# A change to a kernel

A Trainium2 kernel in Tile for eight cores. Each change is traced through the code before it is run; then its result is given, and at the end why.

## The inputs

From the reference program:

~~~python
D_MODEL = 1024
BATCH = 1
SEQ = 128
DEPTH = 2
DEC_BATCH = 1
DEC_SEQ = 1024
PAST_LEN = 128
GRID_W = 64
HEAD_DIM = 64
N_ATT_HEADS = 4
ATT_WIDTH = N_ATT_HEADS * 2 * HEAD_DIM
N_FOURIER_GROUPS = 4
FOURIER_GROUP_DIM = 64
FOURIER_WIDTH = N_FOURIER_GROUPS * FOURIER_GROUP_DIM
N_GMLP_HEADS = 4
GMLP_HEAD_DIM = 64
GMLP_WIDTH = N_GMLP_HEADS * GMLP_HEAD_DIM
CHUNK = 128
MIX_WIDTH = ATT_WIDTH + FOURIER_WIDTH + GMLP_WIDTH
IN_WIDTH = 4 * ATT_WIDTH + 2 * FOURIER_WIDTH + 3 * GMLP_WIDTH
ROPE_THETA = 10000.0
DEEPNORM_ALPHA = (2.0 * DEPTH) ** 0.25
DEEPNORM_BETA = (8.0 * DEPTH) ** -0.25
LN_EPS = 1e-5
RMS_EPS = 1e-5
BLOCK_Q = 128
kernel_name = 'hybrid_diffattn_fnet_gmlp_flow_step'
_drawn_inputs = setup_float32
def setup_float32(seed: int = 0) -> dict:
    key = jax.random.key(0)
    ks = jax.random.split(key, 20)
    f32 = jnp.float32
    def nrm(k, shape, s):
        return jax.random.normal(k, shape, f32) * s
    return {
        'x_prompt': nrm(ks[0], (BATCH, SEQ, D_MODEL), 1.0),
        'x_sample': nrm(ks[1], (DEC_BATCH, DEC_SEQ, D_MODEL), 1.0),
        'c': nrm(ks[2], (DEC_BATCH, D_MODEL), 1.0),
        'cache_k': nrm(ks[3], (DEC_BATCH, DEPTH, N_ATT_HEADS, PAST_LEN, 2 * HEAD_DIM), 1.0),
        'cache_v': nrm(ks[4], (DEC_BATCH, DEPTH, N_ATT_HEADS, PAST_LEN, 2 * HEAD_DIM), 1.0),
        'c_ctx': nrm(ks[5], (D_MODEL,), 1.0),
        'w_ada': nrm(ks[6], (DEPTH, D_MODEL, 3 * D_MODEL), D_MODEL ** -0.5),
        'b_ada': nrm(ks[7], (DEPTH, 3 * D_MODEL), 0.02),
        'w_in': nrm(ks[8], (DEPTH, D_MODEL, IN_WIDTH), D_MODEL ** -0.5),
        'w_out': nrm(ks[9], (DEPTH, MIX_WIDTH, D_MODEL), DEEPNORM_BETA * MIX_WIDTH ** -0.5),
        'lam_q1': nrm(ks[10], (DEPTH, HEAD_DIM), 0.1),
        'lam_k1': nrm(ks[11], (DEPTH, HEAD_DIM), 0.1),
        'lam_q2': nrm(ks[12], (DEPTH, HEAD_DIM), 0.1),
        'lam_k2': nrm(ks[13], (DEPTH, HEAD_DIM), 0.1),
        'subln_w': 1.0 + nrm(ks[14], (DEPTH, 2 * HEAD_DIM), 0.02),
        'fourier_w': nrm(ks[15], (DEPTH, N_FOURIER_GROUPS, FOURIER_GROUP_DIM, FOURIER_GROUP_DIM), FOURIER_GROUP_DIM ** -0.5),
        'gmlp_ws': nrm(ks[16], (DEPTH, N_GMLP_HEADS, CHUNK, CHUNK), CHUNK ** -0.5),
        'gmlp_bs': nrm(ks[17], (DEPTH, N_GMLP_HEADS, CHUNK), 0.02),
        'ln_g': 1.0 + nrm(ks[18], (DEPTH, D_MODEL), 0.02),
        'ln_b': nrm(ks[19], (DEPTH, D_MODEL), 0.02),
    }
def setup_float32(seed=0):
    import zlib
    import numpy as np
    out = dict(_drawn_inputs(seed))
    spreads = {}
    factors = {'cache_k': 6.319,
     'cache_v': 5.984,
     'lam_q1': 8.0,
     'lam_k1': 8.0,
     'lam_q2': 5.034,
     'lam_k2': 4.164,
     'subln_w': 8.0,
     'gmlp_bs': 8.0}
    for name, (base, spread) in spreads.items():
        noise = np.random.default_rng([zlib.crc32(name.encode()), seed]).standard_normal(out[name].shape)
        drawn = base * np.exp(spread * noise) if base else spread * noise
        out[name] = __import__('jax').numpy.asarray(drawn.astype(out[name].dtype))
    for name, factor in factors.items():
        out[name] = (out[name] * factor).astype(out[name].dtype)
    return out
def setup_inputs():
    return {k: jnp.asarray(v).astype(jnp.bfloat16) for k, v in setup_float32(0).items()}
~~~

## The kernel

This version passes the check below. Parts that the changes do not touch are left out, as marked.

~~~python
import math
import numpy as np
import ml_dtypes
import concourse.bass as bass
from concourse import mybir
from concourse.replica_groups import get_cc_xor_peer_info
BF = mybir.dt.bfloat16
F32 = mybir.dt.float32
I32 = mybir.dt.int32
ALU = mybir.AluOpType
ACTF = mybir.ActivationFunctionType
AX = mybir.AxisListType
G8 = [list(range(8))]
SH = ("core_a", "core_b", "hbm")
R = 144
ALPHA = 4.0 ** 0.25
EPS = 1e-5
def input_shard_spec():
    return {
        "x_prompt": (None, SH, None),
        "x_sample": (None, SH, None),
        "w_ada": (None, None, SH),
        "b_ada": (None, SH),
    }
# ... lines 25 to 35 left out
    per = np.zeros((8, 128, 288 + 2048), np.float64)
# ... lines 37 to 56 left out
def op(bank=None, after=(), since=None, cols=None, **alts):
    if "P" in alts and cols is None:
        cols = alts["P"] * 2400.0
    return bank, after, since, alts, cols
class Streams:
    LAT = 0.17
    TICK = 3.4133
    GROUPS = {"S0": ("S00", "S01", "S02"), "S1": ("S10", "S11", "S12")}
    def __init__(self, make):
        self.make = make
        self.reset()
    def reset(self, phase=0.0, prio={}):
        self.t = dict.fromkeys("PAVG", 0.0)
        self.ev = {}
        self.streams = []
        self.cur = 0.0
        self.owner = {}
        self.prio = prio
        self.phase = phase
        self.cols = {-1: 3100.0, -2: 3100.0}
        self.bank = dict.fromkeys(("z0", "z1") + self.GROUPS["S0"] + self.GROUPS["S1"], 0.0)
    def speed(self, t):
        k = int((t + self.phase) // self.TICK)
        if self.cols.get(k - 1, 0.0) < 3100.0:
            return 0.5
        return 0.8125 if self.cols.get(k - 2, 0.0) >= 3100.0 else 1.0
    def count(self, b, d, n):
        k = int((b + self.phase) // self.TICK)
        while n > 0:
            f = min(1.0, ((k + 1) * self.TICK - self.phase - b) / d) if d > 0 else 1.0
            self.cols[k] = self.cols.get(k, 0.0) + n * f
            n -= n * f
            d -= (k + 1) * self.TICK - self.phase - b
            b = (k + 1) * self.TICK - self.phase
            k += 1
            if d <= 1e-9:
                break
    def spawn(self, gen, name):
        r = next(gen, None)
        if r is not None:
            self.streams.append([gen, self.prio.get(name, 0.0), self.cur, r, name])
    def done(self, name):
        self.ev[name] = self.cur
    def free(self, tile):
        for k in self.owner.pop(id(tile))[0]:
            self.bank[k] = self.cur
    def start(self, ready, after, since):
        ts = [self.ev.get(a) if not isinstance(a, float) else a for a in after]
        return None if None in ts else max([ready if since is None else since] + ts)
    def find(self, kind, t0):
        if kind == "S":
            c = [(max(self.bank[k] for k in ks), ks) for ks in self.GROUPS.values() if all(self.bank[k] is not None for k in ks)]
            return min(c, default=None)
        c = [(max(self.bank[k], t0), (k,)) for k in ("z0", "z1") if self.bank[k] is not None]
        want = [self.start(r[2], r[3][1], r[3][2]) for r in self.streams if r[3][0] == "S"]
        if all(w is None or w > t0 + 2.5 for w in want):
            c += [(max(t, t0), (k,)) for k, t in self.bank.items() if k[0] == "S" and t is not None]
        return min(c, default=None)
# ... lines 115 to 153 left out
def kernel(tc, ins, outs):
    nc = tc.nc
    V, S, T, P, Y = nc.vector, nc.scalar, nc.tensor, nc.gpsimd, nc.sync
# ... lines 157 to 159 left out
    with tc.sbuf_pool(name="w", bufs=1) as W, tc.sbuf_pool(name="a", bufs=1) as A, \
            tc.sbuf_pool(name="t", bufs=1) as B, tc.psum_pool(name="ps", bufs=2) as PS:
        turn = [0, 0]
        OFF = {"S0": 0, "S1": 3, "z0": 6, "z1": 7}
        def bank(tag):
            n = OFF[tag[:2]] + (int(tag[2]) if len(tag) == 3 else 0)
            return PS.tile([128, 1536 if tag in ("S0", "S1") else 512], F32, tag=tag, name=tag, bufs=1, offset=2048 * n)[:]
        def shaped(a, shape, dt=F32):
            n = math.prod(shape[1:])
            a = (a if dt == F32 else a.bitcast(dt))[0:shape[0], 0:n]
            if len(shape) == 3:
                return a.rearrange("p (a b) -> p a b", a=shape[1])
            if len(shape) == 4:
                return a.rearrange("p (a b c) -> p a b c", a=shape[1], b=shape[2])
            return a
        def zt(shape=None, dt=F32):
            turn[0] ^= 1
            return shaped(bank("z%d" % turn[0]), shape or [128, 512], dt)
        def st():
            turn[1] ^= 1
            return bank("S%d" % turn[1])
        Q = Streams(bank)
        ET = mybir.EngineType
        with tc.manual_schedule(engines={ET.PE, ET.Activation, ET.DVE, ET.SP}):
            DEPTH = 3
            chain = []
            def dep(a, b, why):
                tc.add_manual_dep(a.ins, b.ins.name, mybir.DependencyInfo(mybir.DependencyClass.Sync, mybir.DependencyReason.DATA), reason=why)
            def ld(out, in_, after=None):
                i = Y.dma_start(out=out, in_=in_)
                if len(chain) >= DEPTH:
                    dep(i, chain[-DEPTH], "bounded load queue")
                if after is not None:
                    dep(i, after, "load order")
                chain.append(i)
            vr = A.tile([22, 128], BF, name="vr")
# ... lines 196 to 199 left out
            com = W.tile([128, 512], BF, name="com")
            Y.dma_start(out=com[:], in_=d_common[:, :])
            wada = [W.tile([128, 8, 384], BF, name=f"wada{l}", tag="wada") for l in range(2)]
            def load_wada(l, raw=False):
                (Y.dma_start if raw else ld)(out=wada[l][:], in_=ins["w_ada"][l].rearrange("(k p) c -> p k c", p=128))
            xr = B.tile([128, 1024], BF, name="xr", tag="xr", bufs=2)
            xc0 = A.tile([16, 1024], BF, name="xc0")
            Y.dma_start(out=xc0[:], in_=ins["x_prompt"][0])
            Y.dma_start(out=xr[:], in_=ins["x_sample"][0])
            load_wada(0, True)
            win = [{}, {}]
            def load_win(l, name, c0, n, after=None):
                if name in "kvqg" and len(name) == 1:
                    pair = "kv" if name in "kv" else "qg"
                    if pair not in win[l]:
                        win[l][pair] = W.tile([128, 8, 1024], BF, name=f"w{pair}{l}", tag=f"w{pair}")
                    o = 512 * pair.index(name)
                    t = win[l][pair][:, :, o:o + 512]
                else:
                    t = W.tile([128, 8, n], BF, name=f"w{name}{l}", tag=f"w{name}")[:]
                src = ins["w_in"][l, :, c0:c0 + n].rearrange("(k p) c -> p k c", p=128)
                for k in range(0, 8, 8 * 256 // n):
                    ld(t[:, k:k + 2048 // n, :], src[:, k:k + 2048 // n, :], after)
                win[l][name] = t
            def load_wout(l):
                t = W.tile([128, 8, 1024], BF, name=f"wout{l}", tag="wout")
                src = ins["w_out"][l].rearrange("(k p) c -> p k c", p=128)
                for k in (4, 6, 0, 2):
                    ld(t[:, k:k + 2, :], src[:, k:k + 2, :])
                win[l]["out"] = t
            load_win(0, "k", 512, 512)
            pid = Y.partition_id()
            per = W.tile([128, 288 + 2048], BF, name="per")
# ... lines 233 to 237 left out
            onesk = W.tile([128, 128], BF, name="onesk")
            V.memset(onesk[:], 1.0 / 1024)
            ones1 = W.tile([128, 128], BF, name="ones1")
            V.memset(ones1[:], 1.0)
            epsT = W.tile([128, 1], F32, name="epsT")
            V.memset(epsT[:], EPS)
            def warm(n):
                z = zt()
                for _ in range(n):
                    T.matmul(z[:], onesk[:], wz[:], start=True, stop=True)
            wz = W.tile([128, 512], BF, name="wz")
            V.memset(wz[:], 0.0)
            warm(8)
            def rsqrt(out, v, eps):
                S.activation(out, v, ACTF.Ln, bias=eps)
                S.activation(out, out, ACTF.Exp, scale=-0.5)
            def rstd_rows(src, name):
                p = src.shape[0]
                bs = B.tile([p, 2, 6], F32, tag=name + "_b", name=name + "b")
                for i in range(2):
                    V.bn_stats(bs[:, i, :], src[:, 512 * i:512 * i + 512])
                mv = B.tile([p, 2], F32, tag=name + "_m", name=name + "m")
                V.bn_aggr(mv[:], bs[:].rearrange("p a b -> p (a b)"))
                rs = B.tile([p, 1], F32, tag=name + "_r", name=name + "_r")
                rsqrt(rs[:], mv[:, 1:2], epsT[0:p, 0:1])
                return mv[:, 0:1], rs[:, 0:1]
            def norm_rows(src, st=None):
                m, rs = st or rstd_rows(src, "ln" + str(src.shape[0]))
                n = B.tile([src.shape[0], 1024], BF, tag="nrm" + str(src.shape[0]), name="nrm")
                V.tensor_scalar(n[:], src, m, rs, ALU.subtract, ALU.mult)
                return n
            def bl(t, n):
                return t.unsqueeze(2).to_broadcast([t.shape[0], t.shape[1], n])
            def bm(t, n):
                return t.unsqueeze(1).to_broadcast([t.shape[0], n, t.shape[1]])
            def norm_cols(src, out):
                sq = B.tile([128, 8, 16], BF, tag="csq", name="csq")
                hi = B.tile([128, 8, 16], BF, tag="chi", name="chi")
# ... lines 276 to 283 left out
                m = B.tile([128, 2, 16], F32, tag="cm", name="cm")
                S.copy(m[:], ps[:])
                yield
                v_ = B.tile([128, 16], F32, tag="cv_", name="cv_")
                P.tensor_tensor(v_[:], m[:, 0, :], m[:, 0, :], ALU.mult)
                P.tensor_tensor(v_[:], m[:, 1, :], v_[:], ALU.subtract)
                rs = B.tile([128, 16], F32, tag="crs", name="crs")
                rsqrt(rs[:], v_[:], epsT[:, 0:1])
                yield
                t = B.tile([128, 8, 16], F32, tag="ct", name="ct")
# ... lines 294 to 299 left out
            cT = A.tile([128, 22], F32, name="cT")
            V.tensor_copy(cT[:], cT_ps[:])
            ce = A.tile([128, 16], F32, name="ce")
# ... lines 303 to 306 left out
            sc = A.tile([128, 2, 8], BF, name="sc")
            V.tensor_mul(sc[:].rearrange("p a b -> p (a b)"), cT[:, 0:16], ce[:])
            def mod_mine(l):
                mp = zt([128, 3, 2])
                for t in range(3):
                    for k in range(8):
                        T.matmul(mp[:, t, :], wada[l][:, k, t * 128:(t + 1) * 128], sc[:, :, k], start=(k == 0), stop=(k == 7))
                mm = A.tile([128, 3, 2], F32, name=f"mm{l}")
                return mm, V.tensor_add(mm[:], mp[:], cT[:, 16 + 3 * l:19 + 3 * l].unsqueeze(2).to_broadcast([128, 3, 2]))
            def gather(dst, src, stream, pattern="R p f -> S p R f"):
                with tc.collective(replica_groups=G8, shared_outs=[dst], sems=1, stream=stream) as cc:
                    (recv,) = cc.sems
                    cc.remote_dma_broadcast_einops(dst, src, remote_sem=recv, repeat=pattern)
                    cc.wait_inc(recv, 16, acquire=[dst])
            modg = [A.tile([128, 8, 6], F32, name=f"modg{l}") for l in range(2)]
# ... lines 322 to 328 left out
            xc = B.tile([128, 8, 16], F32, tag="xc", name="xc", bufs=2)
# ... lines 330 to 333 left out
            nc0 = B.tile([128, 8, 16], F32, tag="ct", name="ct")
            V.tensor_copy(nc0[:], xcn_[:])
            def turned(n):
                zz = [shaped(bank("S0%d" % i), [128, 8, 128], BF) for i in range(2)]
                for k in range(8):
                    T.transpose(zz[k % 2][:, k // 2, :], n[:, k * 128:(k + 1) * 128], ident)
                return zz
# ... lines 341 to 347 left out
            v2 = A.tile([34, 128], BF, name="v2")
# ... lines 349 to 351 left out
            lamt = A.tile([2, 4, 64], BF, name="lamt")
            for i, n in enumerate(["lam_q1", "lam_k1", "lam_q2", "lam_k2"]):
                P.dma_start(out=lamt[:, i, :], in_=ins[n][:, :])
            ck = A.tile([128, 2, 4, 128], BF, name="ck")
            cv = W.tile([128, 2, 4, 128], BF, name="cv")
            gw = A.tile([128, 2, 4, 128], BF, name="gw")
            wf = A.tile([128, 2, 2, 128], BF, name="wf")
            V.memset(wf[:], 0.0)
            bsT = W.tile([128, 2, 2, R], BF, name="bsT")
            bsf = A.tile([128, 2, 2, 128], BF, name="bsf")
            def load_cache(l):
                ld(out=ck[:, l], in_=ins["cache_k"][0, l].rearrange("h k d -> k h d"))
                ld(out=cv[:, l], in_=ins["cache_v"][0, l].rearrange("h k d -> k h d"))
            load_cache(0)
            def load_small(l):
                ld(out=gw[:, l], in_=ins["gmlp_ws"][l].rearrange("h p q -> p h q"))
                for half in range(2):
                    ld(
                        out=wf[half * 64:half * 64 + 64, l, :, half * 64:half * 64 + 64],
                        in_=ins["fourier_w"][l].rearrange("(p h) m e -> h m p e", h=2)[half])
                    ld(
                        out=bsf[half * 64:half * 64 + 64, l, :, :],
                        in_=ins["gmlp_bs"][l].rearrange("(p h) q -> h p q", h=2)[half].unsqueeze(0).to_broadcast([64, 2, 128]))
            def load_lnp(l):
                g_ = W.tile([128, 1024], BF, name=f"gR{l}", tag="gR")
                b_ = W.tile([128, 1024], BF, name=f"bR{l}", tag="bR")
                ld(out=g_[:], in_=ins["ln_g"][l:l + 1, :].to_broadcast([128, 1024]))
                ld(out=b_[:], in_=ins["ln_b"][l:l + 1, :].to_broadcast([128, 1024]))
                return g_, b_
            RL = (("f", 2048), ("m", 2816), ("gf", 2304), ("u", 2560), ("gm", 3072))
            v2T = A.tile([128, 34], F32, name="v2T")
            nlam = W.tile([128, 2], F32, name="nlam")
            subs = W.tile([128, 2], F32, name="subs")
            lam_init = [0.8 - 0.6 * math.exp(-0.3 * l) for l in range(2)]
            ckT = W.tile([128, 2, 4, 128], BF, name="ckT")
            wsT = W.tile([128, 2, 4, 128], BF, name="wsT")
            wsTo = W.tile([128, 2, 4, 16], BF, name="wsTo")
            cw = W.tile([128, 2, 2, 2, 128], BF, name="cw")
            pidp = S.partition_id()
            TIMES = [dict(wk=0., wv=2., wq=5.3, ckl=6.7, v2=3., wf=8.7, wm=10.3, wgf=15.2, wu=16.8, wgm=21.6, wg=24.8, per=28.1, small=32.4,
                          wout=38.6, wada1=43., ck1=49.),
                     dict(wk=0., wv=0., wq=0., wf=0., wm=0., ck0=0., par=0., per=0., small=0., wout=0., wgf=0., wu=0., wgm=0., wg=0.)]
            PRIO = [dict(context=-2.41, context_kv=-2.33, f_proj=-3.0, flip0=-2.57, flip1=-2.36, flip2=-2.39, flip3=-3.0, fourier=-2.39, gate0=-2.39, gate2=-1.75, gate4=-2.36, gate6=-2.0, gateNone=-2.58, gate_row=-2.39, gmlp=-2.38, k_proj=-4.0, k_send=-4.0, keep_warm=0.05, keys0=-3.0, params0=-2.71, params_b=-2.39, prep_keys=-1.56, prep_next=0.0, q_proj=-3.61, scores0=-2.75, scores1=-2.39, scores2=-2.39, scores3=-2.1, split_rows=-2.39, tail=-2.38, v_proj=-1.8, values0=-2.34, values1=-2.39, values2=-2.38, values3=-2.39),
                    dict(context=-0.48, context_kv=-0.41, f_proj=-3.19, flip0=-1.15, flip1=-0.48, flip2=-1.18, flip3=-0.9, fourier=-0.48, gate0=-0.23, gate2=-0.48, gate4=-0.45, gate6=-0.48, gateNone=0.0, gate_row=-0.34, gmlp=-0.48, k_proj=-4.0, k_send=-4.0, keep_warm=0.6, params_b=-0.73, q_proj=-3.5, scores0=-0.48, scores1=-0.48, scores2=-0.48, scores3=-0.48, split_rows=-0.49, tail=-0.34, v_proj=-1.86, values0=-0.48, values1=-0.6, values2=-0.48, values3=-0.63)]
            def trans4(src, dst, copy=None):
                pp = zt([128, 4, 128], BF)
                for h in range(4):
                    T.transpose(pp[:, h, :], src[:, h, :], ident)
                (copy or V.tensor_copy)(dst, pp[:])
            qcp = W.tile([128, 4, 32], BF, name="qcp")
            V.memset(qcp[:], 0.0)
            idL = W.tile([128, 2, 128], BF, name="idL")
            qp = W.tile([128, 2, 4, 128], BF, name="qp")
            V.memset(qp[:], 0.0)
            for l in range(2):
# ... lines 407 to 409 left out
                s1 = B.tile([128, 8, 2], F32, tag="s1", name="s1")
                V.tensor_scalar_add(s1[:], mg[:, 8:16, :], 1.0)
                hT = B.tile([128, 8, R], BF, tag="hT", name="hT")
# ... lines 413 to 422 left out
                def proj(ps_ap, wt, col):
                    for k in range(8):
                        T.matmul(ps_ap, wt[:, k, col:col + 128], hT[:, k, :], start=(k == 0), stop=(k == 7))
                def rowproj(ps_ap, wt, c0, n):
                    for k in range(8):
                        T.matmul(ps_ap, hT[:, k, 0:128], wt[:, k, c0:c0 + n], start=(k == 0), stop=(k == 7))
                def ctxproj(ps_ap, wt, col):
                    for k in range(8):
                        T.matmul(ps_ap, wt[:, k, col:col + 128], hT[:, k, 128:R], start=(k == 0), stop=(k == 7))
                def two(s, i):
                    return s[:, 512 * i:512 * i + 288].rearrange("p (a b) -> p a b", a=2)
                Q.reset((.5, 0.)[l], PRIO[l])
                pk = B.tile([128, 576], BF, tag="pk", name="pk")
                pv = B.tile([128, 576], BF, tag="pv", name="pv")
                pf = B.tile([128, 320], BF, tag="pf", name="pf")
                vm = B.tile([128, 8, 64], BF, tag="vm", name="vm")
                ksb = B.tile([128, 4, R], BF, tag="ksb", name="ksb")
                t1 = B.tile([128, 4, 128], BF, tag="rk1", name="rk1")
                t2 = B.tile([128, 4, 128], BF, tag="rk2", name="rk2")
                qsb = B.tile([128, 4, R], BF, tag="qsb", name="qsb")
                q1 = B.tile([128, 4, 128], F32, tag="rq1", name="rq1")
                q2 = B.tile([128, 4, 128], F32, tag="rq2", name="rq2")
                kall = W.tile([128, 8, 576], BF, name="kall", tag="kall")
                vall = W.tile([128, 8, 576], BF, name="vall", tag="vall")
                fall = W.tile([128, 8, 320], BF, name="fall", tag="fall")
                def k_proj(i):
# ... lines 449 to 467 left out
                    V.tensor_add(pk[:, 256 * i:256 * i + 256].rearrange("p (a b) -> p a b", a=2), t1[:, sl], t2[:, sl])
                    Q.done(("k", i))
                def k_send():
                    yield op(A=.15, after=[("k", 0), ("k", 1)])
                    S.copy(pk[:, 512:576].rearrange("p (a b) -> p a b", a=4), ksb[:, :, 128:R])
                    gather(kall[:], pk[:], "k")
                    Q.ev["kall"] = Q.cur + (8., 6.)[l]
                def q_proj(i):
                    z_ = yield op("z", P=1.0, after=["wq"])
                    z = shaped(z_, [128, 2, R])
                    sl = slice(2 * i, 2 * i + 2)
                    for j in range(2):
                        proj(z[:, j, :], w["q"], (2 * i + j) * 128)
                    t0 = Q.cur
                    yield op(A=.3)
                    S.activation(qsb[:, sl, :], z, ACTF.Copy, scale=0.125)
                    sw_ = yield op("z", P=.12)
                    sw = shaped(sw_, [128, 2, 128])
                    T.matmul(sw, perm, qsb[:, sl, 0:128], start=True, stop=True)
                    ts = Q.cur
                    yield op(since=t0, V=.34)
                    V.scalar_tensor_tensor(q1[:, sl, :], z[:, :, 0:128], 0.125, bm(cosT, 2), ALU.mult, ALU.mult)
                    Q.free(z_)
                    yield op(since=ts, V=.34)
                    V.tensor_mul(q2[:, sl], sw, bm(sinT, 2))
                    Q.free(sw_)
                    t0 = Q.cur
                    for m in range(2):
                        ms = slice(64 * m, 64 * m + 64)
                        e = yield op(since=t0, V=.34)
                        EG[e].tensor_tensor(qp[ms, m, sl], q1[ms, sl], q2[ms, sl], ALU.add)
                    Q.done(("q", i))
                def v_proj():
# ... lines 501 to 509 left out
                    yield op(V=.13)
                    V.tensor_copy(pv[:, 512:576], z2[:, 0:64])
                    Q.free(z2)
                    gather(vall[:], pv[:], "v")
                    Q.ev["vall"] = Q.cur + (10., 6.)[l]
                def f_proj():
                    z = yield op("z", P=1.8, after=["wf", "wm"])
                    rowproj(z[:, 0:256], w["f"], 0, 256)
                    rowproj(z[:, 256:512], w["m"], 0, 256)
                    t0 = Q.cur
                    z2 = yield op("z", P=.45, cols=512.)
                    for t in range(4):
                        wt = w["f"] if t < 2 else w["m"]
                        ctxproj(z2[:, 16 * t:16 * t + 16], wt, (t % 2) * 128)
                    yield op(since=t0, A=.27)
                    S.copy(pf[:, 0:256], z[:, 0:256])
                    yield op(V=.13)
                    V.tensor_copy(pf[:, 256:320], z2[:, 0:64])
                    Q.free(z2)
                    gather(fall[:], pf[:], "f")
                    Q.ev["fall"] = Q.cur + (10., 7.)[l]
                    yield op(A=.27)
                    S.copy(vm[:, 0:4, :].rearrange("p a b -> p (a b)"), z[:, 256:512])
                    Q.free(z)
                    Q.done("fvm")
                def params0():
                    z_ = yield op("z", P=.06, cols=34., after=["v2"])
                    v2p = shaped(z_, [128, 34], BF)
                    T.transpose(v2p, v2[:], ident[0:34, 0:34])
# ... lines 539 to 542 left out
                    ones2 = A.tile([2, 128], F32, name="ones2")
                    V.memset(ones2[:], 1.0)
                    yield op(V=.15)
                    lp = A.tile([2, 2, 64], F32, name="lp")
                    V.tensor_mul(lp[:], lamt[:, 0::2, :], lamt[:, 1::2, :])
                    yield op(V=.15)
                    ls = A.tile([2, 2], F32, name="ls")
# ... lines 550 to 553 left out
                    nl = A.tile([2, 1], F32, name="nl")
                    V.tensor_sub(nl[:], ls[:, 1:2], ls[:, 0:1])
                    yield op(V=.07)
                    i2 = A.tile([2, 2], F32, name="i2")
# ... lines 558 to 567 left out
                    Q.free(z_)
                    Q.done("par")
                def keys0():
                    yield op(V=.0, after=["ckl"])
                    yield from tr4(ck[:, 0], ckT[:, 0])
                    Q.done("ck0")
                if l == 0:
                    for nme, c0 in RL:
                        load_win(0, nme, c0, 256)
                    load_win(0, "g", 1536, 512)
                    ld(per[:, 288:], per_src[:, 288:])
                    load_small(0)
                    load_wout(0)
                    gR, bR = load_lnp(0)
                    load_wada(1)
                    for nme, c0, n in (("k", 512, 512), ("v", 1024, 512)):
                        load_win(1, nme, c0, n)
                    load_cache(1)
                    load_small(1)
                    load_win(1, "q", 0, 512)
                    for nme, c0 in RL:
                        load_win(1, nme, c0, 256)
                    load_win(1, "g", 1536, 512)
                sg = B.tile([128, 8, R], BF, tag="sg", name="sg")
                uT = B.tile([128, 2, R], BF, tag="uT", name="uT")
                mT = B.tile([128, 8, R], BF, tag="mT", name="mT")
                gB = B.tile([128, 1024], BF, tag="gB", name="gB")
                CP = {"A": S.copy, "V": V.tensor_copy, "G": P.tensor_copy}
                EG = {"V": V, "G": P}
                def gates(*jobs):
                    for name, wt, c0, a, tag in jobs:
# ... lines 599 to 609 left out
                        zs = B.tile([128, 2, R], F32, tag={"a": "zsa", "b": "zsb", "c": "ksb", "d": "pk"}[tag], name="zs")
# ... lines 611 to 613 left out
                        e = B.tile([128, 2, R], F32, tag={"a": "tha", "b": "thb", "c": "qsb", "d": "pv"}[tag], name="th")
# ... lines 615 to 623 left out
                def scores(h, m):
# ... lines 625 to 629 left out
                    ng = B.tile([128, 1], F32, tag="ls_g", name="ng", bufs=8)
                    V.tensor_reduce(ng[:], s[:, 0:1152], axis=AX.X, op=ALU.max, negate=True)
                    yield op(A=1.2, after=[("aT", 0, j0) for j0 in (0, 5) if h == 3])
                    pe = B.tile([128, 1152], BF, tag="ls_p%d%d" % (h % 3, m), name="pe")
                    sm = B.tile([128, 1], F32, tag="ls_m", name="sm", bufs=8)
# ... lines 635 to 638 left out
                def flip(h, aT, j0, n):
                    tp = yield op("z", P=.055 * n)
                    tb = tp.bitcast(BF)
                    for j in range(n):
                        T.transpose(tb[:, 128 * j:128 * j + 128], probs[h, 1][0][:, (j0 + j) * 128:(j0 + j + 1) * 128], ident)
                    e = yield op(A=.055 + .106 * n, V=.065 + .067 * n)
                    CP[e](aT[:, j0:j0 + n, :], tb[:, 0:128 * n].rearrange("p (a b) -> p a b", a=n))
                    Q.free(tp)
                    Q.done(("aT", h, j0))
                def weights(s0, s1_, tag, bufs):
                    yield op(V=.08)
                    r1 = B.tile([128, 1], F32, tag=tag + "_r", name="r1", bufs=bufs)
                    V.reciprocal(r1[:], s1_[:])
                    yield op(V=.22)
                    d = B.tile([128, 128], BF, tag=tag + "_d", name="d1", bufs=bufs)
                    V.tensor_scalar(d[:], idL[:, l, :], s0[:, 0:1], r1[:, 0:1], ALU.mult, ALU.mult)
                    return d
                def rms(o_ps, s0, tag, bufs):
                    e_ = B.tile([128, 1], F32, tag=tag + "_e", name="e_", bufs=bufs)
                    P.tensor_scalar(e_[:], s0[:], s0[:, 0:1], 128.0 * EPS, ALU.mult, ALU.mult)
                    yield op(A=.26)
                    junk = B.tile([128, 128], BF, tag=tag + "_j", name="junk", bufs=2)
                    ss = B.tile([128, 1], F32, tag=tag + "_s", name="ss", bufs=bufs)
                    S.activation(junk[:], o_ps, ACTF.Square, accum_out=ss[:])
                    yield op(A=.19)
                    S.activation(ss[:], ss[:], ACTF.Ln, bias=e_[:, 0:1])
                    yield op(A=.10)
                    S.activation(ss[:], ss[:], ACTF.Exp, scale=-0.5)
                    return ss
                def values(h):
# ... lines 669 to 680 left out
                    aT = B.tile([128, 9, 128], BF, tag="aT%d" % (h % 2), name="aT")
# ... lines 682 to 691 left out
                    osb = B.tile([128, 128], BF, tag="osb", name="osb", bufs=4)
# ... lines 693 to 699 left out
                    Q.free(tp)
                    Q.done(("mT", h))
                kcf = B.tile([128, 4, 8, 16], BF, tag="kcf", name="kcf")
                zcf = B.tile([128, 4, 8, 16], BF, tag="zcf", name="zcf")
                vc = B.tile([128, 512], BF, tag="vc", name="vc")
                kc = B.tile([128, 4, 128], BF, tag="kc", name="kc")
                def tr4(src, dst):
                    z_ = yield op("z", P=.3)
                    z = shaped(z_, [128, 4, 128], BF)
                    for t in range(4):
                        T.transpose(z[:, t, :], src[:, t].rearrange("p r i -> p (r i)") if len(src.shape) == 4 else src[:, t], ident)
                    e = yield op(A=.48, V=.35)
                    CP[e](dst, z)
                    Q.free(z_)
                def norm_cols(src, out):
                    t0 = Q.cur
                    yield op(A=.16)
                    hi = B.tile([128, 8, 16], BF, tag="chi", name="chi")
                    S.copy(hi[:], src)
                    yield op(since=t0, G=.38)
                    sq = B.tile([128, 8, 16], BF, tag="csq", name="csq")
# ... lines 721 to 727 left out
                    m = B.tile([128, 2, 16], F32, tag="cm", name="cm")
# ... lines 729 to 731 left out
                    v_ = B.tile([128, 16], F32, tag="cv_", name="cv_")
# ... lines 733 to 737 left out
                    rs = B.tile([128, 16], F32, tag="crs", name="crs")
# ... lines 739 to 742 left out
                    t = B.tile([128, 8, 16], F32, tag="ct", name="ct")
# ... lines 744 to 748 left out
                def context(xc, last):
# ... lines 750 to 757 left out
                    xa = B.tile([128, 8, 16], F32, tag="xa", name="xa")
                    P.tensor_scalar(xa[:], xc[:], ALPHA, 0.0, ALU.mult, ALU.add)
                    pr = []
                    for m in range(2):
# ... lines 762 to 768 left out
                        ng = B.tile([128, 1], F32, tag="cs_g", name="ng", bufs=2)
                        V.tensor_reduce(ng[:], z[:, 0:128], axis=AX.X, op=ALU.max, negate=True)
                        yield op(A=.35)
                        pe = B.tile([128, 128], BF, tag="cs_p", name="pe", bufs=2)
                        sm = B.tile([128, 1], F32, tag="cs_m", name="sm", bufs=2)
# ... lines 774 to 782 left out
                    aTc = B.tile([128, 128], BF, tag="aTc", name="aTc")
# ... lines 784 to 790 left out
                    oc = B.tile([128, 128], BF, tag="oc", name="oc")
# ... lines 792 to 806 left out
                    rc = B.tile([128, 8, 16], F32, tag="rc", name="rc")
# ... lines 808 to 814 left out
                    xn = B.tile([128, 8, 16], F32, tag="xc", name="xc", bufs=2)
# ... lines 816 to 823 left out
                    xb = B.tile([128, 8, 16], BF, tag="xb", name="xb")
# ... lines 825 to 830 left out
                    xp_sb = B.tile([16, 1024], BF, tag="nrm16", name="xp_sb")
                    S.copy(xp_sb[:], xo2)
                    Q.free(z)
                    xp_all = W.tile([16, 8, 1024], BF, name="xp_all", tag="wqg")
                    gather(xp_all[:], xp_sb[:], "p")
                    Y.dma_start(out=outs[0][0].rearrange("(r p) f -> p r f", p=16), in_=xp_all[:])
                def context_kv():
                    yield op(V=.0, after=["zcf"])
                    yield from tr4(zcf, vc[:].rearrange("p (a b) -> p a b", a=4))
                    Q.done("vc")
                    yield from tr4(kcf, kc[:])
                    Y.dma_start(out=outs[3][0, l].rearrange("h k d -> k h d"), in_=vc[:].rearrange("p (h d) -> p h d", h=4))
                    Y.dma_start(out=outs[2][0, l].rearrange("h k d -> k h d"), in_=kc[:])
                fc = B.tile([128, 256], BF, tag="fc", name="fc")
                def split_rows():
                    yield op(G=.55, after=["fall"])
                    zf_ = B.tile([128, 4, 8, 16], BF, tag="zfc", name="zfc")
                    P.tensor_copy(zf_[:], fall[:, :, 256:320].rearrange("p r (t i) -> p t r i", t=4))
                    z_ = yield op("z", P=.3)
                    zp = shaped(z_, [128, 512], BF)
                    for t in range(4):
                        T.transpose(zp[:, 128 * t:128 * t + 128], zf_[:, t].rearrange("p r i -> p (r i)"), ident)
                    yield op(A=.27)
                    S.copy(vm[:, 4:8, :].rearrange("p a b -> p (a b)"), zp[:, 256:512])
                    Q.done("vm")
                    yield op(A=.27)
                    S.copy(fc[:], zp[:, 0:256])
                    Q.free(z_)
                    Q.done("fc")
                def fourier():
# ... lines 861 to 866 left out
                    zf = B.tile([128, 2, 2, R], BF, tag="zf", name="zf")
# ... lines 868 to 883 left out
                def gmlp():
                    yield op(A=.5, after=["vm", "fvm", ("q", 0), ("q", 1)])
                    vsq = B.tile([128, 8, 64], F32, tag="rq2", name="vsq")
                    S.activation(vsq[:], vm[:], ACTF.Square)
                    vs = B.tile([128, 8], F32, tag="vs", name="vs")
                    vq = B.tile([128, 8], F32, tag="vq", name="vq")
# ... lines 890 to 897 left out
                    vt = B.tile([128, 8], F32, tag="vt", name="vt")
# ... lines 899 to 905 left out
                    vn = B.tile([128, 8, 64], BF, tag="vn", name="vn")
                    vd = B.tile([128, 8, 64], F32, tag="rq2", name="vd")
# ... lines 908 to 918 left out
                    gt_ = B.tile([128, 2, R], BF, tag="gt_", name="gt_")
# ... lines 920 to 926 left out
                def gate_row():
                    gd = B.tile([128, 8, 128], BF, tag="rq1", name="gd")
                    yield op(G=2.8, after=[("q", 0), ("q", 1)])
                    for k in range(8):
                        P.tensor_scalar(gd[:, k, :], ident, mg[:, 16 + k, 0:1], 1.0, ALU.mult, ALU.mult)
                    for i in range(2):
                        gp = yield op("z", P=.22)
                        T.matmul(gp[:], ones1[:], gd[:, 4 * i:4 * i + 4, :], start=True, stop=True)
                        e = yield op(A=.48, V=.6)
                        CP[e](gB[:, 512 * i:512 * i + 512], gp[:])
                        Q.free(gp)
                    Q.done("gB")
# ... lines 939 to 958 left out
                def tail():
# ... lines 960 to 967 left out
                    rr = B.tile([128, 1024], F32, tag="rr", name="rr")
                    bs = B.tile([128, 2, 6], F32, tag="lnr_b", name="lnrb")
# ... lines 970 to 990 left out
                    mv = B.tile([128, 2], F32, tag="lnr_m", name="lnrm")
# ... lines 992 to 994 left out
                    rs = B.tile([128, 1], F32, tag="lnr_r", name="lnr_r")
                    S.activation(rs[:], mv[:, 1:2], ACTF.Ln, bias=epsT[:, 0:1])
                    yield op(A=.1)
                    S.activation(rs[:], rs[:], ACTF.Exp, scale=-0.5)
                    t1_ = Q.cur
                    for i in range(2):
                        yield op(since=t0, V=.6)
                        V.scalar_tensor_tensor(rr[:, sl[i]], rr[:, sl[i]], mv[:, 0:1], gR[:, sl[i]], ALU.subtract, ALU.mult)
                        ts[i] = Q.cur
                    xn = B.tile([128, 1024], BF, tag="xr", name="xr", bufs=2)
                    for i in range(2):
                        yield op(since=max(ts[i], t1_), V=.6)
                        V.scalar_tensor_tensor(xn[:, sl[i]], rr[:, sl[i]], rs[:, 0:1], bR[:, sl[i]], ALU.mult, ALU.add)
                        ts[i] = Q.cur
                    xrn.append(xn)
                    if l == 0:
                        bs = B.tile([128, 2, 6], F32, tag="ln128_b", name="ln128b")
# ... lines 1012 to 1015 left out
                        mv = B.tile([128, 2], F32, tag="ln128_m", name="ln128m")
                        V.bn_aggr(mv[:], bs[:].rearrange("p a b -> p (a b)"))
                        yield op(A=.19)
                        rs = B.tile([128, 1], F32, tag="ln128_r", name="ln128_r")
# ... lines 1020 to 1022 left out
                        n = B.tile([128, 1024], BF, tag="nrm128", name="nrm")
# ... lines 1024 to 1029 left out
                def keep_warm():
                    while "end" not in Q.ev:
                        z = yield op("z", P=.22)
                        if "end" not in Q.ev:
                            T.matmul(z, onesk[:], wz[:], start=True, stop=True)
                        Q.free(z)
                def prep_next():
                    z_ = yield op("z", P=.3, cols=50.0, after=["wada1"])
                    mp = shaped(z_, [128, 3, 2])
                    for t in range(3):
                        for k in range(8):
                            T.matmul(mp[:, t, :], wada[1][:, k, t * 128:(t + 1) * 128], sc[:, :, k], start=(k == 0), stop=(k == 7))
                    yield op(V=.1)
                    m1 = A.tile([128, 3, 2], F32, name="mm1")
                    V.tensor_add(m1[:], mp, cT[:, 19:22].unsqueeze(2).to_broadcast([128, 3, 2]))
                    Q.free(z_)
                    gather(modg[1][:], m1[:].rearrange("p a b -> p (a b)"), "m")
                def prep_keys():
                    yield op(V=.0, after=["ck1"])
                    yield from tr4(ck[:, 1], ckT[:, 1])
# ... lines 1050 to 1069 left out
                if l == 0:
                    nc0, nrm = xcn[1], xrn[1]
                    gR, bR = load_lnp(1)
                    load_wout(1)
            xs_all = W.tile([128, 8, 1024], BF, name="xs_all", tag="wkv")
# ... lines 1075 to 1090 left out
~~~

## The check

Each version is built for the chip and then run in the instruction-level simulator with its race detector on. The run must end, and the outputs must be finite and agree with the reference within bounds. A version can fail by a data race, a semaphore race, a deadlock, NaN or inf, wrong values, a read of memory that it has not written, or a refusal by the build. The simulator fills memory that was never written with NaN and refuses most reads of bytes that still belong to an earlier tile. Tile gives a tile its slot at its first write; tiles of one tag take their slots in the order in which the code first writes them, while other ready work may be reordered; a deadlock over slots is found when the kernel is built.

## Change 1, to the kernel above

~~~diff
--- before.py
+++ after.py
@@ -208,7 +208,7 @@
             Y.dma_start(out=xr[:], in_=ins["x_sample"][0])
             load_wada(0, True)
             win = [{}, {}]
-            def load_win(l, name, c0, n, after=None):
+            def load_win(l, name, c0, n, after=None, small=None):
                 if name in "kvqg" and len(name) == 1:
                     pair = "kv" if name in "kv" else "qg"
                     if pair not in win[l]:
@@ -220,12 +220,14 @@
                 src = ins["w_in"][l, :, c0:c0 + n].rearrange("(k p) c -> p k c", p=128)
                 for k in range(0, 8, 8 * 256 // n):
                     ld(t[:, k:k + 2048 // n, :], src[:, k:k + 2048 // n, :], after)
+                    for _ in range(2):
+                        next(small or iter(()), None)
                 win[l][name] = t
-            def load_wout(l):
+            def load_wout(l, after=None):
                 t = W.tile([128, 8, 1024], BF, name=f"wout{l}", tag="wout")
                 src = ins["w_out"][l].rearrange("(k p) c -> p k c", p=128)
                 for k in (4, 6, 0, 2):
-                    ld(t[:, k:k + 2, :], src[:, k:k + 2, :])
+                    ld(t[:, k:k + 2, :], src[:, k:k + 2, :], after)
                 win[l]["out"] = t
             load_win(0, "k", 512, 512)
             pid = Y.partition_id()
@@ -364,14 +366,19 @@
                 ld(out=cv[:, l], in_=ins["cache_v"][0, l].rearrange("h k d -> k h d"))
             load_cache(0)
             def load_small(l):
-                ld(out=gw[:, l], in_=ins["gmlp_ws"][l].rearrange("h p q -> p h q"))
                 for half in range(2):
                     ld(
                         out=wf[half * 64:half * 64 + 64, l, :, half * 64:half * 64 + 64],
                         in_=ins["fourier_w"][l].rearrange("(p h) m e -> h m p e", h=2)[half])
+                    yield
+                ld(out=gw[:, l], in_=ins["gmlp_ws"][l].rearrange("h p q -> p h q"))
+                yield
+                for half in range(2):
                     ld(
                         out=bsf[half * 64:half * 64 + 64, l, :, :],
                         in_=ins["gmlp_bs"][l].rearrange("(p h) q -> h p q", h=2)[half].unsqueeze(0).to_broadcast([64, 2, 128]))
+                    if half == 0:
+                        yield
             def load_lnp(l):
                 g_ = W.tile([128, 1024], BF, name=f"gR{l}", tag="gR")
                 b_ = W.tile([128, 1024], BF, name=f"bR{l}", tag="bR")
@@ -388,9 +395,9 @@
             wsTo = W.tile([128, 2, 4, 16], BF, name="wsTo")
             cw = W.tile([128, 2, 2, 2, 128], BF, name="cw")
             pidp = S.partition_id()
-            TIMES = [dict(wk=0., wv=2., wq=5.3, ckl=6.7, v2=3., wf=8.7, wm=10.3, wgf=15.2, wu=16.8, wgm=21.6, wg=24.8, per=28.1, small=32.4,
-                          wout=38.6, wada1=43., ck1=49.),
-                     dict(wk=0., wv=0., wq=0., wf=0., wm=0., ck0=0., par=0., per=0., small=0., wout=0., wgf=0., wu=0., wgm=0., wg=0.)]
+            TIMES = [dict(wk=0., wv=3.1, wq=6.3, ckl=8.5, v2=3., wf=12., wm=14., wgf=15.8, wu=17.4, wgm=18.9, wg=25., per=28., small=26.,
+                          wout=36.5, wada1=40.5, ck1=48.),
+                     dict(wk=0., wv=0., wq=0., wf=0., wm=0., ck0=0., par=0., per=0., small=0., wout=28., wgf=0., wu=2., wgm=4., wg=8.)]
             PRIO = [dict(context=-2.41, context_kv=-2.33, f_proj=-3.0, flip0=-2.57, flip1=-2.36, flip2=-2.39, flip3=-3.0, fourier=-2.39, gate0=-2.39, gate2=-1.75, gate4=-2.36, gate6=-2.0, gateNone=-2.58, gate_row=-2.39, gmlp=-2.38, k_proj=-4.0, k_send=-4.0, keep_warm=0.05, keys0=-3.0, params0=-2.71, params_b=-2.39, prep_keys=-1.56, prep_next=0.0, q_proj=-3.61, scores0=-2.75, scores1=-2.39, scores2=-2.39, scores3=-2.1, split_rows=-2.39, tail=-2.38, v_proj=-1.8, values0=-2.34, values1=-2.39, values2=-2.38, values3=-2.39),
                     dict(context=-0.48, context_kv=-0.41, f_proj=-3.19, flip0=-1.15, flip1=-0.48, flip2=-1.18, flip3=-0.9, fourier=-0.48, gate0=-0.23, gate2=-0.48, gate4=-0.45, gate6=-0.48, gateNone=0.0, gate_row=-0.34, gmlp=-0.48, k_proj=-4.0, k_send=-4.0, keep_warm=0.6, params_b=-0.73, q_proj=-3.5, scores0=-0.48, scores1=-0.48, scores2=-0.48, scores3=-0.48, split_rows=-0.49, tail=-0.34, v_proj=-1.86, values0=-0.48, values1=-0.6, values2=-0.48, values3=-0.63)]
             def trans4(src, dst, copy=None):
@@ -401,6 +408,7 @@
             qcp = W.tile([128, 4, 32], BF, name="qcp")
             V.memset(qcp[:], 0.0)
             idL = W.tile([128, 2, 128], BF, name="idL")
+            kvs = []
             qp = W.tile([128, 2, 4, 128], BF, name="qp")
             V.memset(qp[:], 0.0)
             for l in range(2):
@@ -471,7 +479,7 @@
                     yield op(A=.15, after=[("k", 0), ("k", 1)])
                     S.copy(pk[:, 512:576].rearrange("p (a b) -> p a b", a=4), ksb[:, :, 128:R])
                     gather(kall[:], pk[:], "k")
-                    Q.ev["kall"] = Q.cur + (8., 6.)[l]
+                    Q.ev["kall"] = Q.cur + (6., 8.)[l]
                 def q_proj(i):
                     z_ = yield op("z", P=1.0, after=["wq"])
                     z = shaped(z_, [128, 2, R])
@@ -511,7 +519,8 @@
                     V.tensor_copy(pv[:, 512:576], z2[:, 0:64])
                     Q.free(z2)
                     gather(vall[:], pv[:], "v")
-                    Q.ev["vall"] = Q.cur + (10., 6.)[l]
+                    Q.ev["vall"] = max(Q.cur + 8., Q.ev["kall"] + (8., 4.)[l])
+                    Q.done("vsent")
                 def f_proj():
                     z = yield op("z", P=1.8, after=["wf", "wm"])
                     rowproj(z[:, 0:256], w["f"], 0, 256)
@@ -523,11 +532,14 @@
                         ctxproj(z2[:, 16 * t:16 * t + 16], wt, (t % 2) * 128)
                     yield op(since=t0, A=.27)
                     S.copy(pf[:, 0:256], z[:, 0:256])
-                    yield op(V=.13)
-                    V.tensor_copy(pf[:, 256:320], z2[:, 0:64])
+                    yield op(V=.13, after=["vsent"])
+                    i_ = V.tensor_copy(pf[:, 256:320], z2[:, 0:64])
                     Q.free(z2)
                     gather(fall[:], pf[:], "f")
-                    Q.ev["fall"] = Q.cur + (10., 7.)[l]
+                    Q.ev["fall"] = max(Q.cur + 6., Q.ev["vall"] + 2.5)
+                    if l == 1:
+                        load_wout(1, i_)
+                        lnp.append(load_lnp(1))
                     yield op(A=.27)
                     S.copy(vm[:, 0:4, :].rearrange("p a b -> p (a b)"), z[:, 256:512])
                     Q.free(z)
@@ -572,18 +584,18 @@
                     yield from tr4(ck[:, 0], ckT[:, 0])
                     Q.done("ck0")
                 if l == 0:
+                    small = load_small(0)
                     for nme, c0 in RL:
-                        load_win(0, nme, c0, 256)
-                    load_win(0, "g", 1536, 512)
+                        load_win(0, nme, c0, 256, small=small if nme == "gm" else None)
+                    load_win(0, "g", 1536, 512, small=small)
                     ld(per[:, 288:], per_src[:, 288:])
-                    load_small(0)
                     load_wout(0)
-                    gR, bR = load_lnp(0)
+                    lnp = [load_lnp(0)]
                     load_wada(1)
-                    for nme, c0, n in (("k", 512, 512), ("v", 1024, 512)):
-                        load_win(1, nme, c0, n)
+                    small = load_small(1)
+                    load_win(1, "k", 512, 512, small=small)
+                    load_win(1, "v", 1024, 512, small=small)
                     load_cache(1)
-                    load_small(1)
                     load_win(1, "q", 0, 512)
                     for nme, c0 in RL:
                         load_win(1, nme, c0, 256)
@@ -701,8 +713,8 @@
                     Q.done(("mT", h))
                 kcf = B.tile([128, 4, 8, 16], BF, tag="kcf", name="kcf")
                 zcf = B.tile([128, 4, 8, 16], BF, tag="zcf", name="zcf")
-                vc = B.tile([128, 512], BF, tag="vc", name="vc")
-                kc = B.tile([128, 4, 128], BF, tag="kc", name="kc")
+                vc = B.tile([128, 512], BF, tag="vc%d" % l, name="vc")
+                kc = B.tile([128, 4, 128], BF, tag="kc%d" % l, name="kc")
                 def tr4(src, dst):
                     z_ = yield op("z", P=.3)
                     z = shaped(z_, [128, 4, 128], BF)
@@ -839,8 +851,11 @@
                     yield from tr4(zcf, vc[:].rearrange("p (a b) -> p a b", a=4))
                     Q.done("vc")
                     yield from tr4(kcf, kc[:])
-                    Y.dma_start(out=outs[3][0, l].rearrange("h k d -> k h d"), in_=vc[:].rearrange("p (h d) -> p h d", h=4))
-                    Y.dma_start(out=outs[2][0, l].rearrange("h k d -> k h d"), in_=kc[:])
+                    kvs.append((vc, kc))
+                    if l == 1:
+                        for i in range(2):
+                            Y.dma_start(out=outs[3][0, i].rearrange("h k d -> k h d"), in_=kvs[i][0][:].rearrange("p (h d) -> p h d", h=4))
+                            Y.dma_start(out=outs[2][0, i].rearrange("h k d -> k h d"), in_=kvs[i][1][:])
                 fc = B.tile([128, 256], BF, tag="fc", name="fc")
                 def split_rows():
                     yield op(G=.55, after=["fall"])
@@ -997,6 +1012,7 @@
                     yield op(A=.1)
                     S.activation(rs[:], rs[:], ACTF.Exp, scale=-0.5)
                     t1_ = Q.cur
+                    gR, bR = lnp[l]
                     for i in range(2):
                         yield op(since=t0, V=.6)
                         V.scalar_tensor_tensor(rr[:, sl[i]], rr[:, sl[i]], mv[:, 0:1], gR[:, sl[i]], ALU.subtract, ALU.mult)
@@ -1069,8 +1085,6 @@
                 xr = xrn[0]
                 if l == 0:
                     nc0, nrm = xcn[1], xrn[1]
-                    gR, bR = load_lnp(1)
-                    load_wout(1)
             xs_all = W.tile([128, 8, 1024], BF, name="xs_all", tag="wkv")
             with tc.collective(replica_groups=G8, shared_outs=[xs_all[:]], sems=7, stream="x") as cc:
                 for arm in tc.SwitchCoreId([ET.Pool], n=128):
~~~

### Trace

**1. Hunks in diff order.**
- `load_win` gains `small` and calls `next` twice after each piece. `load_wout` gains `after`.
- `load_small` becomes a generator, `wf` halves first, then `gw`, then `bsf` (A pool, index `l`).
- `TIMES` numbers change. `kvs = []` is added.
- `kall`, `vall` and `fall` estimates change, and an event `vsent` is added. The `pf` tail copy waits for `vsent` in the planner.
- `load_wout(1, i_)` and `load_lnp(1)` move into layer 1's `f_proj` (tags `wout`, `gR`, `bR`).
- Layer 0's load list is reordered, and `lnp` replaces `gR, bR`.
- `vc` and `kc` get per-layer tags, and the four K/V output DMAs are all issued in layer 1.
- `tail` reads `lnp[l]`. The old layer-0 epilogue loads are removed.

**2. Does the generator run to its end?** `load_small` issues five loads: `wf` half 0, `wf` half 1, `gw`, `bsf` half 0, `bsf` half 1. There are four yields, and the fifth `next` issues the last load and ends. For layer 0, `gm` has n=256, so `range(0, 8, 8)` gives one piece and two `next` calls. `g` has n=512, so `range(0, 8, 4)` gives two pieces and four calls. That is six calls for five loads, and the sixth returns the default `None`. For layer 1, `k` and `v` give four each, eight in all. `small or iter(())` keeps the generator, since a generator object is true. A load with no `small` makes a fresh empty iterator. Every byte of `gw`, `wf` and `bsf` that was loaded before is still loaded.

**3. Could the new Y order block itself?** Layer 0: ..., `u`, `gm`, `wf`, `wf`, `g` first half, `gw`, `bsf`, `g` second half, `bsf`, `per`, `wout0`, `gR0`, `bR0`, `wada1`, then `k1` with the small loads, `v1`, the cache. The small tiles hold both layers side by side (`[:, l]`), so they wait for no slot. `k1` takes the `wkv` slot once the layer-0 projections have read it, and those need only loads that stand earlier on Y. `ck1` stands behind `k1` and `v1`; its reader `prep_keys` is planned from 48, long after `k_proj` and `v_proj`. `chain[-DEPTH]` always points three loads back. No cycle appears.

**4. Does any consumer of the small loads come before its writer in the code?** The loads are emitted before the layer's streams are run; layer 1's during layer 0. The events in `TIMES` only shape the planned order, and Tile adds the semaphores from the tile accesses. `params_b` is partly left out, but its source tiles and their indices do not change. Closed by `small = load_small(0)` standing in the load block with its six calls.

**5. `Q.ev["kall"]` in `v_proj`: can it be missing?** `max(Q.cur + 8., Q.ev["kall"] + ...)` raises `KeyError` if the `v` gather is planned before `k_send`. In layer 0 `wk=0.` and `wv=3.1`; in layer 1 both are 0. Priorities are -4.0 for `k_proj` and `k_send` against -1.8 and -1.86 for `v_proj`. The picker `run` is left out, but lower values are used for the steps needed first, and `k_send` is a single short ACT step after the two `k` events. `v_proj` has PE work and several copies first. The key is expected to be there. `f_proj` reads `Q.ev["vall"]` only after a step with `after=["vsent"]`, and `vsent` is set after `vall`, so that read is safe by construction.

**6. `f_proj` now holds two banks until `vsent`. Can it starve `v_proj`?** `z` and `z2` stay owned while the step waits. In layer 1 `f_proj` has priority -3.19 against -1.86 and weights at 0, so it may go first. If z0 and z1 are both taken, `find` may lend S banks when `all(w is None or w > t0 + 2.5 ...)`. Score requests wait on `kall`, either absent (None) or set 8 units ahead. So up to six more banks are available while `v_proj` needs two. The K and Q projections free theirs without waiting on `f_proj`. In layer 0 `wf=12.` and `wm=14.` come far behind `wv=3.1`. No planner stall follows.

**7. Do engine orders cross because of it?** PE may emit the `f` matmuls, then the `v` matmuls; DVE then copies `v` and after it `pf`. `z2`'s bank is passed on only after `Q.free(z2)`, which stands after the copy. Each dependency points backwards in emission order. The `v` gather is now always emitted before the `f` gather. All eight cores build the same order, so the streams match.

**8. The moved loads: slots and the explicit dependency.** `i_ = V.tensor_copy(...)` is an instruction handle, as `dep` takes with `.ins`. `load_wout(1, i_)` makes four loads that wait for it. `i_` needs layer 1's `f`, `m` and `hT`; the weight loads stand earlier on Y. The `wout` slot is released by layer-0 readers, emitted before layer 1. `gR` and `bR` likewise: their last layer-0 readers are in `tail` of layer 0. Nothing behind these loads on Y is needed by `i_`. No cycle.

**9. Is `win[1]["out"]` present when read?** `win[l]["out"] = t` is now set in `f_proj` rather than before the layer. The reads are in left-out lines of `tail` and `context`. The output projection consumes `mT`, part of which comes from the Fourier branch and so from `fall`, set by the same `f_proj`. An access to the key in a generator's opening lines would fail, but no such line is printed. `wout=28.` in layer 1 also delays the planned reads.

**10. `lnp` scope.** `lnp = [load_lnp(0)]` binds a kernel local that `f_proj` and `tail` close over. `lnp.append` gives index 1 before `tail` of layer 1 gets near its normalisation. `gR, bR = lnp[l]` makes both local in `tail`; the printed uses come after it. Left-out lines 960 to 990 could only break this by an earlier use; the printed code uses these weights after the mean and variance.

**11. Late output of K and V.** `kvs.append((vc, kc))` stores layer 0's tiles, then layer 1's; `range(2)` writes `outs[3][0, i]` and `outs[2][0, i]` from the matching entry. With one shared tag, layer 1's first write would have waited for a DMA emitted after it. The tags `vc0`, `vc1`, `kc0`, `kc1` remove that. Each DMA reads a tile that `tr4` fully wrote. Growth is 2 KiB per partition; the total cannot be formed with tiles left out, and a rough sum of the printed ones lies below the 208 KiB which the Trainium skill gives as usable.

**12. Tags shared with the gates.** `pk`, `pv`, `ksb` and `qsb` are reused by gate jobs. Layer 0 gates start at 15.8 or later; in layer 1 `wu`, `wgm` and `wg` move from 0 to 2, 4 and 8, which delays reuse. The guards are partly left out, but the new numbers do not bring the reuse before the `k` and `v` sends.

**13. Weighing.** No fault follows from the printed lines. The riskiest new access is the layer-0 `vc` and `kc` read by DMAs issued in layer 1, closed by `tag="vc%d" % l` and `tag="kc%d" % l`. Remaining doubt lies in hidden uses of `w["out"]` and `gR`, the total space and the order made by `run`. The forecast is a pass.

Verdict before the run: it passes the check (chance of passing: 85 in 100).

### Result

The version passed the check.

## Why change 1 passed

A near version read memory that it had not written, or went out of bounds:

~~~text
concourse.bass_interp.WorkerFailure: Worker process crashed during simulation: 1 (exit code 1), 2 (exit code 1), 4 (exit code 1), 5 (exit code 1), 7 (exit code 1)
Worker 1 raised RuntimeError: Attempt to read data for sbuf tensor bsf_268 (id: 42) accessed memory that's partially uninitialized
(The other workers' errors are in this exception's `raised`, and on stderr.)
~~~

From that version to this one:

~~~diff
--- before.py
+++ after.py
@@ -585,7 +585,8 @@
                     Q.done("ck0")
                 if l == 0:
+                    small = load_small(0)
                     for nme, c0 in RL:
-                        load_win(0, nme, c0, 256)
-                    load_win(0, "g", 1536, 512, small=load_small(0))
+                        load_win(0, nme, c0, 256, small=small if nme == "gm" else None)
+                    load_win(0, "g", 1536, 512, small=small)
                     ld(per[:, 288:], per_src[:, 288:])
                     load_wout(0)
~~~

The easiest place to break was the split of `load_small` into pieces pulled by `next`. A generator's loads exist only if something pulls them, and the five loads need five pulls. In the near version the only puller for layer 0 was `load_win(0, "g", 1536, 512, small=load_small(0))`. With n=512 that loop makes two trips of two `next` calls, so four loads are issued: both `wf` halves, `gw`, and `bsf` half 0. The write of `bsf` partitions 64 to 127 for layer 0 was never emitted. The message fits: `bsf_268` "accessed memory that's partially uninitialized". The reading instruction is not named; the unwritten part is likely that half.

The passing version creates `small = load_small(0)` once and hands the same generator to `gm` (one trip, two pulls) and then to `g` (four pulls): six pulls for five loads, the sixth returning the default `None`. Layer 1 pulls eight times, through `k` and `v`. The deciding rule is Python's, read from the code: a generator body runs only as far as it is advanced, and nothing here drains the rest. Tile can order a read after a write only if that write was issued.

The trace in hindsight. The forecast was right. Step 2 decided it: five loads, four yields, six pulls for layer 0 and eight for layer 1, all of which recount correctly. It is exactly the count on which the near version fails. Step 5 guessed the planner's order between `k_send` and `v_proj`, since `run` is left out; the pass settles that the key was there. Steps 9 and 10 rested on left-out lines of `tail` and `context`; the pass settles that `win[1]["out"]` and `gR` were bound in time. Steps 11 and 12 left the space total and the gate guards open; the build and the simulator run accepted both. None of this was run on a chip.

To carry over. When straight-line loads become a generator advanced from other loops, count the pulls over all callers against the loads, since the load after the last yield needs one more pull and an unpulled load leaves its bytes unwritten.
